# A change to a kernel

A Trainium2 kernel in Tile for eight cores. Each change is traced through the code before it is run; then its result is given, and at the end why.

## The inputs

From the reference program:

~~~python
D_MODEL = 1024
BATCH = 1
SEQ = 512
DEPTH = 2
GRID_W = 64
CTX_LEN = 256
NA_HEADS = 8
NA_HEAD_DIM = 64
NA_WIN_H = 8
NA_WIN_W = 16
DN_HEADS = 4
DN_HEAD_DIM = 128
DN_CONV = 5
DN_CHUNK = 64
FN_GROUPS = 4
FN_GROUP_DIM = 128
N_BRANCH = 3
MLP_HIDDEN = 4 * D_MODEL
ROPE_BASE = 10000.0
EPS = 1e-6
NA_W = NA_HEADS * NA_HEAD_DIM
DN_W = DN_HEADS * DN_HEAD_DIM
FN_W = FN_GROUPS * FN_GROUP_DIM
CTX_SIDE_W = 2 * NA_W + 2 * DN_W + 4 * DN_HEADS
IN_W = CTX_SIDE_W + NA_W + 2 * DN_W + FN_W + N_BRANCH * D_MODEL
SIDE_SIZES = (NA_W, NA_W, DN_W, DN_W, 2 * DN_HEADS, 2 * DN_HEADS)
REST_SIZES = (NA_W, DN_W, DN_W, FN_W, N_BRANCH * D_MODEL)
kernel_name = 'hybrid_na_deltanet_fnet_diffusion_block'
_drawn_inputs = setup_float32
def setup_float32(seed: int = 0) -> dict:
    key = jax.random.key(0)
    ks = jax.random.split(key, 24)
    f32 = jnp.float32
    d = D_MODEL
    nrm = lambda k, shape, s: jax.random.normal(k, shape, f32) * s
    a_init = jax.random.uniform(ks[0], (DEPTH, 2, DN_HEADS), f32, 1.0, 16.0)
    dt = jnp.exp(jax.random.uniform(ks[1], (DEPTH, 2, DN_HEADS), f32, math.log(1e-3), math.log(1e-1)))
    return {
        'x': nrm(ks[2], (BATCH, SEQ, d), 1.0),
        'c': nrm(ks[3], (BATCH, d), 1.0),
        'ctx': nrm(ks[4], (BATCH, CTX_LEN, d), 1.0),
        'c_ctx': nrm(ks[5], (d,), 1.0),
        'w_ada': nrm(ks[6], (DEPTH, d, 6 * d), 0.5 * d ** -0.5),
        'b_ada': nrm(ks[7], (DEPTH, 6 * d), 0.02),
        'norm1': 1.0 + nrm(ks[8], (DEPTH, d), 0.02),
        'w_in': nrm(ks[9], (DEPTH, d, IN_W), d ** -0.5),
        'conv_w': nrm(ks[10], (DEPTH, DN_CONV, 3 * DN_W), DN_CONV ** -0.5),
        'a_log': jnp.log(a_init),
        'dt_bias': dt + jnp.log(-jnp.expm1(-dt)),
        'dn_norm': 1.0 + nrm(ks[11], (DEPTH, DN_HEAD_DIM), 0.02),
        'rpb': nrm(ks[12], (DEPTH, NA_HEADS, 2 * NA_WIN_H - 1, 2 * NA_WIN_W - 1), 0.1),
        'w_na_o': nrm(ks[13], (DEPTH, NA_W, d), NA_W ** -0.5),
        'w_dn_o': nrm(ks[14], (DEPTH, DN_W, d), DN_W ** -0.5),
        'w_fn': nrm(ks[15], (DEPTH, FN_W, d), FN_W ** -0.5),
        'w_out': nrm(ks[16], (DEPTH, d, d), d ** -0.5),
        'norm2': 1.0 + nrm(ks[17], (DEPTH, d), 0.02),
        'w_mlp1': nrm(ks[18], (DEPTH, d, MLP_HIDDEN), d ** -0.5),
        'w_mlp2': nrm(ks[19], (DEPTH, MLP_HIDDEN, d), MLP_HIDDEN ** -0.5),
        'norm_f': 1.0 + nrm(ks[20], (d,), 0.02),
    }
def setup_float32(seed=0):
    import zlib
    import numpy as np
    out = dict(_drawn_inputs(seed))
    spreads = {}
    factors = {'norm1': 8.0, 'dn_norm': 8.0, 'rpb': 28.601, 'norm2': 4.918, 'norm_f': 8.287}
    for name, (base, spread) in spreads.items():
        noise = np.random.default_rng([zlib.crc32(name.encode()), seed]).standard_normal(out[name].shape)
        drawn = base * np.exp(spread * noise) if base else spread * noise
        out[name] = __import__('jax').numpy.asarray(drawn.astype(out[name].dtype))
    for name, factor in factors.items():
        out[name] = (out[name] * factor).astype(out[name].dtype)
    return out
def setup_inputs():
    return {k: jnp.asarray(v).astype(jnp.bfloat16) for k, v in setup_float32(0).items()}
~~~

## The kernel

This version passes the check below. Parts that the changes do not touch are left out, as marked.

~~~python
import numpy as np
import ml_dtypes
from contextlib import ExitStack
import concourse.bass as bass
import concourse.tile as tile
from concourse import mybir
from concourse.kernels.custom_comms.mesh import tile_mesh_reducescatter_device, tile_mesh_alltoall_device
F32 = mybir.dt.float32
I32 = mybir.dt.int32
BF = mybir.dt.bfloat16
FH = mybir.dt.float16
AF = mybir.ActivationFunctionType
ALU = mybir.AluOpType
AX = mybir.AxisListType.X
W8 = ("core_a", "core_b", "hbm")
G8 = [list(range(8))]
LAT, CTX, T = 512, 256, 768
NEG = -1.0e30
LVL = [1, 2, 4, 8, 16, 32, 64]
NF = [4, 5, 0, 1, 2, 3]
NB = [5, 4, 3, 2, 1, 0]
# ... lines 22 to 37 left out
def _consts():
    P = np.arange(128)
# ... lines 40 to 59 left out
    cs = np.stack([cos, sin], 0).transpose(2, 0, 1, 3)
# ... lines 61 to 63 left out
    def tdft(n):
        tt = np.arange(n)
# ... lines 66 to 81 left out
def kernel(tc, ins, outs):
# ... lines 83 to 96 left out
    with st:
# ... lines 98 to 100 left out
        sp = st.enter_context(tc.sbuf_pool(name="sp", bufs=2))
# ... lines 102 to 104 left out
        drp = st.enter_context(tc.tile_pool(name="drp", bufs=1, space=bass.MemoryType.DRAM))
        def PM(dt=F32, n=512):
            return pm.tile([128, n], dt, tag="pm", name="pm")
        def PF(dt=F32, n=512):
            return pf.tile([128, n], dt, tag="pf", name="pf")
        def ct(name, shape, dt=FH, pool=cp, tag=None):
            return pool.tile(shape, dt, name=name, tag=tag or name)
        dma = nc.sync.dma_start
        V, S_, G_, PE = nc.vector, nc.scalar, nc.gpsimd, nc.tensor
        rows0 = ct("rows0", [16, 128], BF)
        rows = ct("rows", [64, 128], BF)
        rows2 = ct("rows2", [64, 128], BF)
        identb = ct("identb", [128, 128], BF)
        wada = []
# ... lines 119 to 131 stand in the diff
              "g2": ("wC", 0, 128), "g0": ("wC", 128, 128), "g1": ("wC", 256, 128)}
        WSZ = {"wA": 464, "wB": 384, "wC": 384}
        WCOL = {"vab": ((448, None, 16), (384, 512 + pid * 64, 64)), "k": ((0, 1024 + hd, 128),), "q": ((128, 2576 + hd, 128),),
                "v": ((256, 1536 + hd, 128),), "na": ((0, 2064 + pid * 64, 64), (64, pid * 64, 64)), "fn": ((128, 3600 + hd, 128),),
                "z": ((256, 3088 + hd, 128),), "g0": ((128, 4112 + pid * 128, 128),), "g1": ((256, 5136 + pid * 128, 128),),
                "g2": ((0, 6160 + pid * 128, 128),)}
        def load_win(l, key):
            w = W[l]
            tn = WI[key][0]
            if tn not in w:
                w[tn] = wp.tile([128, 8, WSZ[tn]], BF, name="%s_%d" % (tn, l), tag=tn)
            wi = ins["w_in"][l].rearrange("(k p) n -> p k n", p=128)
            for dst, off, n in WCOL[key]:
                dma(out=w[tn][:, :, dst:dst + n], in_=wi[:, :, 2048:2064] if off is None else wi[:, :, bass.ds(off, n)])
        def load_mrg(l, hd_=False):
            w = W[l]
            t = w["wna"] = wp.tile([64, 8, 128], BF, name="wna%d" % l, tag="wna")
            if hd_:
                V.tensor_scalar(out=t[:, 0, 0:1], in0=mark["ap"][0:64], scalar1=0.0, scalar2=None, op0=ALU.mult)
            dma(out=t[:], in_=ins["w_na_o"][l].rearrange("(k p) n -> p k n", p=64))
            t = w["wdn"] = wp.tile([128, 4, 128], BF, name="wdn%d" % l, tag="wdn")
# ... lines 153 to 165 left out
        mark = {}
        def hold(dst):
            G_.tensor_scalar(out=dst, in0=mark["ap"], scalar1=0.0, scalar2=None, op0=ALU.mult)
        dma(out=rows0[0:8, :], in_=ins["c"].rearrange("o (k p) -> (o k) p", p=128))
        dma(out=rows0[8:16, :], in_=ins["c_ctx"].rearrange("(k p) -> k p", p=128))
        load_ada(0, 0)
        xin = ct("xin", [96, 1024], BF, pool=ap, tag="gate")
        S_.dma_start(out=identb[:], in_=inl("ident", BF)[:, :])
        S_.dma_start(out=xin[0:64, :], in_=ins["x"][0])
        dma(out=xin[64:96, :], in_=ins["ctx"][0])
        dma(out=rows[40:42, :], in_=ins["b_ada"][0, bass.ds(pid * 256, 256)].rearrange("(j p) -> j p", p=128))
        dma(out=rows[0:16, :], in_=ins["norm1"].rearrange("l (k p) -> (l k) p", p=128))
        dma(out=rows[42:46, :], in_=ins["b_ada"][0, bass.ds(2048 + pid * 512, 512)].rearrange("(j p) -> j p", p=128))
        dma(out=rows[46:48, :], in_=ins["b_ada"][1, bass.ds(pid * 256, 256)].rearrange("(j p) -> j p", p=128))
        dma(out=rows[48:52, :], in_=ins["b_ada"][1, bass.ds(2048 + pid * 512, 512)].rearrange("(j p) -> j p", p=128))
        dma(out=rows[16:32, :], in_=ins["norm2"].rearrange("l (k p) -> (l k) p", p=128))
        dma(out=rows[32:40, :], in_=ins["norm_f"].rearrange("(k p) -> k p", p=128))
        identf = ct("identf", [128, 128], F32)
        dma(out=identf[:], in_=inl("ident", F32)[:, :])
        load_win(0, "vab")
        load_win(0, "k")
        dma(out=rows2[0:2, :], in_=ins["dn_norm"])
# ... lines 188 to 192 left out
        identh = ct("identh", [128, 128])
        dma(out=identh[:], in_=inl("ident")[:, :])
        alog = ct("alog", [128, 2, 2], BF)
        dma(out=alog[:, 0, :], in_=ins["a_log"].rearrange("l d h -> (l d h)").partition_broadcast(128))
        dma(out=alog[:, 1, :], in_=ins["dt_bias"].rearrange("l d h -> (l d h)").partition_broadcast(128))
        def cj(name, shape, dt=FH):
            t = ct(name, shape, dt)
            src = inl(name, dt)
# ... lines 201 to 203 left out
        dma(out=hot[:], in_=inl("hot", F32)[bass.ds(pid * 128, 128), :, :])
        idj = cj("idj", [128, 2, 128])
# ... lines 206 to 213 left out
        rope = ct("rope", [128, 2, 4, 128])
# ... lines 215 to 217 left out
        def cj2(t, name):
            nd = len(t.shape)
            dma(out=t[:], in_=inl(name)[(bass.ds(jj * 128, 128),) + tuple(slice(None) for _ in range(nd - 1))])
        def load_bias(l):
            rp = drp.tile([64, 15, 128], BF, name="rp%d" % l)
            dma(out=rp[:, :, :], in_=zero[0:64, :].unsqueeze(1).to_broadcast([64, 15, 128]))
            dma(out=rp[:, :, 48:79], in_=ins["rpb"][l, 0].unsqueeze(0).to_broadcast([64, 15, 31]))
            bt = ct("bt%d" % l, [128, 16, 64], BF, tag="bt")
            G_.memset(bt[:], 0.0)
            src = rp[:, :, :]
            for par in range(2):
                skew = bass.AP(src.tensor, src.offset + 63, [[15 * 128 - 1, 64], [128, 15], [1, 64]])
                dma(out=bt[par * 64:par * 64 + 64, par:par + 15, :], in_=skew)
            V.tensor_tensor(out=bt[:], in0=bt[:], in1=wmask[:].unsqueeze(1).to_broadcast([128, 16, 64]), op=ALU.add)
            bias.append(bt)
        def loads(l):
            if l == 0:
                hold(rope[:, 0, 0, 0:1])
                cj2(rope, "rope")
                hold(lmask[:, 0, 0:1])
                cj2(lmask, "lmask")
                hold(wmask[:, 0:1])
                dma(out=wmask[:], in_=inl("wmask", BF)[:, :])
                hold(zero[:, 0:1])
# ... lines 242 to 249 stand in the diff
                dma(out=dftc[:], in_=inl("dftc")[:, :])
                hold(dftl[:, 0, 0, 0:1])
                cj2(dftl, "dftl")
                hold(dftx[:, 0, 0, 0:1])
                cj2(dftx, "dftx")
                hold(W[0]["wB"][:, 0, 256:257])
                load_win(0, "z")
                for key in ("g2", "g0", "g1"):
                    if key == "g2":
# ... lines 259 to 264 stand in the diff
                    if l == 0:
                        load_mrg(0, True)
                    yield
                    continue
                src, kk, n = {"wout": ("w_out", 8, 1024), "w1": ("w_mlp1", 8, 512), "w2": ("w_mlp2", 4, 1024)}[nm]
                W[l][nm] = wp.tile([128, kk, n], BF, name="%s_%d" % (nm, l), tag=nm)
                for c in range(4):
                    hold(W[l][nm][:, c * (kk // 4), 0:1])
                    load_wide(l, nm, src, kk, n, c)
                    if nm == "wout" or c % 2:
                        yield
        ones = ct("ones", [128, 128], BF)
        V.memset(ones[:], 1.0)
        tw = ct("tw", [128, 1], F32)
        S_.activation(tw[:], ones[:, 0:1], AF.Tanh)
        onesf = ct("onesf", [128, 128], F32)
        V.memset(onesf[:], 1.0)
        mhalf = ct("mhalf", [128, 8], F32)
        G_.memset(mhalf[:], -0.5)
        def rsqrt(out, in_, eps):
            pp, n = out.shape
            t = sp.tile([128, 8], F32, name="rsq", tag="rsq")[0:pp, 0:n]
            V.tensor_scalar(out=t, in0=in_, scalar1=eps, scalar2=None, op0=ALU.add)
            G_.tensor_tensor(out=out, in0=t, in1=mhalf[0:pp, 0:n], op=ALU.pow)
        def allgather(dst, src, pat="R p f -> S p R f"):
            with tc.collective(replica_groups=G8, shared_outs=[dst], sems=1) as cc:
                (rv,) = cc.sems
                inc = cc.remote_dma_broadcast_einops(dst, src, remote_sem=rv, repeat=pat)
# ... lines 293 to 295 left out
        def send(cc, i, dst, src, pat="R p f -> S p R f"):
            inc = cc.remote_dma_broadcast_einops(dst, src, remote_sem=cc.sems[i], repeat=pat)
            cc.wait_inc(cc.sems[i], inc, acquire=[dst])
        p = PM(BF, 128)
        PE.transpose(p[:, 0:16], rows0[:, :], identb[0:16, 0:16])
        sc = ct("sc", [128, 128], F32)
        V.tensor_copy(sc[:, 0:16], p[:, 0:16])
        th = ct("cth", [128, 16], F32)
        S_.activation(th[:], sc[:, 0:16], AF.Tanh, scale=0.5)
        V.scalar_tensor_tensor(out=th[:], in0=th[:], scalar=1.0, in1=sc[:, 0:16], op0=ALU.add, op1=ALU.mult)
        cs = ct("cs", [128, 2, 8])
        V.tensor_scalar(out=cs[:].rearrange("p v k -> p (v k)"), in0=th[:], scalar1=0.5, scalar2=None, op0=ALU.mult)
        p = PM(BF, 128)
        PE.transpose(p[:, 0:52], rows[0:52, :], identb[0:52, 0:52])
        V.tensor_copy(sc[:, 16:68], p[:, 0:52])
        nrm1 = sc[:, 16:32].rearrange("p (l k) -> p l k", l=2)
        nrm2 = sc[:, 32:48].rearrange("p (l k) -> p l k", l=2)
        nrmf = sc[:, 48:56]
        bada = sc[:, 56:68].rearrange("p (l j) -> p l j", l=2)
        dnw = sc[:, 68:70]
# ... lines 316 to 349 stand in the diff
            E.tensor_tensor(out=t[:], in0=identh[:].unsqueeze(1).unsqueeze(1).to_broadcast([128, 3, 5, 128]),
                            in1=cw[:, :, l, :].unsqueeze(3).to_broadcast([128, 3, 5, 128]), op=ALU.mult)
            dgs.append(t)
        nal = ct("nal", [128, 2], F32)
        dtb = ct("dtb", [128, 2], F32)
        def late_consts(src):
            z1 = ct("z1", [128, 1], F32)
            mark["ap"] = src
            hold(z1[:])
            p = PM(BF, 128)
            PE.transpose(p[:, 0:32], rows2[0:32, :], identb[0:32, 0:32])
            V.tensor_scalar(out=sc[:, 68:100], in0=p[:, 0:32], scalar1=z1[:], scalar2=None, op0=ALU.add)
            make_dg(0, V)
            V.tensor_scalar(out=dtb[:], in0=alog[:, 1, :], scalar1=z1[:], scalar2=None, op0=ALU.add)
            S_.activation(nal[:], alog[:, 0, :], AF.Exp, bias=z1[:])
            V.tensor_scalar(out=nal[:], in0=nal[:], scalar1=-1.0, scalar2=None, op0=ALU.mult)
        xo = ct("xo", [128, 8, 96], F32)
        p = PM(BF, 1024)
# ... lines 368 to 374 stand in the diff
        PC = [(0, 32, 0), (32, 64, 0), (64, 96, 1)]
        def spread(p, n):
            s1 = sp.tile([96, 1], F32, name="s1", tag="s1")[0:n]
            rsqrt(s1, p, 1024 * 1e-6)
            dg1 = sp.tile([96, 96], F32, name="dg1", tag="dg1", bufs=1)[0:n, 0:n]
            V.tensor_scalar(out=dg1, in0=identf[0:n, 0:n], scalar1=s1, scalar2=32.0, op0=ALU.mult, op1=ALU.mult)
            p = PM()
            PE.matmul(p[:, 0:n], lhsT=onesf[0:n, :], rhs=dg1, start=True, stop=True)
            return p[:, 0:n]
        def norm_stats(a, b, key):
            n = b - a
            sq = sp.tile([128, 8, 96], BF, name="sqx", tag="sqx", bufs=1)[:, :, 0:n]
            S_.activation(sq, xo[:, :, a:b], AF.Square)
            p = PM()
            for k in range(8):
                PE.matmul(p[0:n, 0:1], lhsT=sq[:, k, :], rhs=ones[:, 0:1], start=(k == 0), stop=(k == 7))
            return spread(p[0:n, 0:1], n)
        def h_piece(l, q, pc, hT, r, cc, i):
            A, B = mods[l]["AB%d" % q]
            a, b, v = PC[pc]
            xa = sp.tile([128, 8, 32], F32, name="xa", tag="xa")
            G_.tensor_tensor(out=xa[:], in0=xo[:, :, a:b], in1=A[:, v, :].unsqueeze(2).to_broadcast([128, 8, 32]), op=ALU.mult)
            ho = sp.tile([128, 8, 32], FH, name="ho", tag="ho")
# ... lines 398 to 403 left out
        ALLS = [(0, 512), (512, 256)]
        LATS = [(0, 512)]
# ... lines 406 to 411 left out
        def proj(hT, w, key, segs, P):
            tn, c0, m = WI[key]
            for t0, n in segs:
                p = P()
                for k in range(8):
                    PE.matmul(p[0:m, 0:n], lhsT=w[tn][:, k, c0:c0 + m], rhs=hsub(hT, k, t0, n), start=(k == 0), stop=(k == 7))
                yield p, t0, n
        def f3(a):
            return a.rearrange("p (m i) -> p m i", i=128)
        def layer(l, hT):
            w = W[l]
            last = l == 1
            segs = LATS if last else ALLS
            TT = 512 if last else T
            nch = TT // 128
            q0 = 2 if last else 0
            R = {}
            def dn():
                vT = ap.tile([64, T], FH, name="vT", tag="vT")
                abT = ap.tile([16, T], F32, name="abT", tag="sc3")
                cin, sil = {}, {}
                for key in ("k", "q", "v"):
                    t = cin[key] = ap.tile([128, 776], FH, name="cin" + key, tag="cin" + key)
# ... lines 435 to 453 stand in the diff
                    PE.transpose(pab[:, s * 16:s * 16 + 16], abT[:, n * 128:(n + 1) * 128], identf[0:16, 0:16])
                hp = sp.tile([128, 6, 2, 2, 8], F32, name="hp", tag="hp", bufs=1)
                pv = pab[:, 0:96].rearrange("p (s m e) -> p s m e", m=2, e=8)
                for b, dst, src in ((0, slice(0, 6), slice(0, 6)), (1, slice(0, 2), slice(1, None, -1)), (1, slice(2, 6), slice(5, 1, -1))):
                    nn = dst.stop - dst.start
                    V.tensor_tensor(out=hp[:, dst, :, b, :], in0=pv[:, src], in1=hot[:, b, :].unsqueeze(1).unsqueeze(1).to_broadcast([128, nn, 2, 8]), op=ALU.mult)
                abs_ = sp.tile([128, 6, 2], F32, name="abs", tag="abs")
                V.tensor_reduce(out=abs_[:].rearrange("p s m -> p (s m)"), in_=hp[:].rearrange("p s m b e -> p (s m) (b e)"), axis=AX, op=ALU.add)
                def st6(nm, shape=(6,)):
                    return sp.tile([128] + list(shape), F32, name=nm, tag=nm)
                beta, bth = st6("beta"), st6("bth")
                sx, na_, ey, u, y1, g = st6("sx"), st6("nabs"), st6("ey"), st6("lu"), st6("y1"), st6("g")
                def soft(i):
                    if i == 0:
                        S_.activation(bth[:], abs_[:, :, 1], AF.Tanh, scale=0.5)
                        V.tensor_scalar(out=beta[:], in0=bth[:], scalar1=0.5, scalar2=0.5, op0=ALU.mult, op1=ALU.add)
                        V.tensor_scalar(out=sx[:], in0=abs_[:, :, 0], scalar1=dtb[:, l:l + 1], scalar2=None, op0=ALU.add)
                        V.scalar_tensor_tensor(out=na_[:], in0=sx[:], scalar=-1.0, in1=sx[:], op0=ALU.mult, op1=ALU.min)
                        S_.activation(ey[:], na_[:], AF.Exp)
                        V.tensor_scalar(out=u[:], in0=ey[:], scalar1=-0.30685, scalar2=1.0, op0=ALU.mult, op1=ALU.add)
                        V.tensor_tensor(out=u[:], in0=u[:], in1=ey[:], op=ALU.mult)
                        V.tensor_scalar(out=y1[:], in0=ey[:], scalar1=1.0, scalar2=None, op0=ALU.add)
                    if 1 <= i <= 3:
                        eu = st6("eu")
# ... lines 478 to 501 stand in the diff
                V.tensor_tensor(out=gU[:], in0=ucum[:].unsqueeze(1).to_broadcast([128, 6, 128]), in1=g[:].unsqueeze(2).to_broadcast([128, 6, 128]), op=ALU.mult)
                pl = PM()
                PE.matmul(pl[:, 0:6], lhsT=ucum[:], rhs=g[:], start=True, stop=True)
                PE.matmul(pl[:, 6:12], lhsT=onesf[:], rhs=g[:], start=True, stop=True)
                cm = st6("cm", (12,))
                V.tensor_copy(cm[:], pl[:, 0:12])
                ed = st6("ed", (12,))
                S_.activation(ed[:], cm[:], AF.Exp)
                eg, dl = ed[:, 0:6], ed[:, 6:12]
                tail = st6("tail")
                V.tensor_tensor(out=tail[:], in0=cm[:, 6:12], in1=cm[:, 0:6], op=ALU.subtract)
                S_.activation(tail[:], tail[:], AF.Exp)
                nbt, bh, ncm = st6("nbt"), st6("bh"), st6("ncm")
# ... lines 515 to 517 left out
                dt_ = ap.tile([128, 6, 128], FH, name="dt_", tag="dt_")
                for gi in range(2):
                    p = PM()
                    PE.matmul(p[:, 0:384], lhsT=onesf[:], rhs=gU[:, gi * 3:gi * 3 + 3, :], start=True, stop=False)
                    PE.matmul(p[:, 0:384], lhsT=identb[:], rhs=negm[:].unsqueeze(1).to_broadcast([128, 3, 128]), start=False, stop=True)
                    for m in range(3):
# ... lines 524 to 553 stand in the diff
                eq = st6("eq")
                V.tensor_tensor(out=eq[:, q0:6], in0=rq[:, q0:6], in1=eg[:, q0:6], op=ALU.mult)
# ... lines 556 to 576 stand in the diff
                qT = ap.tile([128, 6, 128], FH, name="qT", tag="qT")
                p = PM(FH, 1024)
                for s in range(6):
                    PE.transpose(p[:, s * 128:(s + 1) * 128], kn[:, s, :], identh[:])
                S_.copy(kT[:], f3(p[:, 0:768]))
                mark["ap"] = kT[:, 0, 0:1]
                yield 1
                BT = ap.tile([128, 6, 128], FH, name="BT", tag="BT")
                BL = ap.tile([128, 7, 6, 128], FH, name="BL", tag="BL")
                X, XT, Y = [None] * 2, [None] * 2, [None] * 2
                idr = identh[:].unsqueeze(1).to_broadcast([128, 3, 128])
                def mask(s, gi, E):
                    E.tensor_tensor(out=BL[:, s, gi * 3:gi * 3 + 3], in0=BT[:, gi * 3:gi * 3 + 3], in1=lmask[:, s, :].unsqueeze(1).to_broadcast([128, 3, 128]), op=ALU.mult)
                for gi in range(2):
                    p = PM()
                    for m in range(3):
                        s = gi * 3 + m
                        PE.matmul(p[:, m * 128:(m + 1) * 128], lhsT=kT[:, s, :], rhs=kT[:, s, :], start=True, stop=True)
                    for m in range(3):
                        s = gi * 3 + m
                        V.scalar_tensor_tensor(out=BT[:, s, :], in0=p[:, m * 128:(m + 1) * 128], scalar=beta[:, s:s + 1], in1=dt_[:, s, :], op0=ALU.mult, op1=ALU.mult)
# ... lines 598 to 607 left out
                for gi in range(2):
                    p = PM()
                    for m in range(3):
                        PE.matmul(p[:, m * 128:(m + 1) * 128], lhsT=BL[:, 0, gi * 3 + m, :], rhs=identh[:], start=True, stop=True)
                    X[gi] = sp.tile([128, 3, 128], FH, name="X%d" % gi, tag="X%d" % gi)
                    XT[gi] = sp.tile([128, 3, 128], FH, name="XT%d" % gi, tag="XT%d" % gi)
                    V.tensor_tensor(out=X[gi][:], in0=idr, in1=f3(p[:, 0:384]), op=ALU.subtract)
                    V.tensor_tensor(out=XT[gi][:], in0=idr, in1=BL[:, 0, gi * 3:gi * 3 + 3], op=ALU.subtract)
                qkm = ap.tile([128, 6, 128], FH, name="qkm", tag="qkm")
                for lv in range(1, 7):
                    py = [None] * 2
                    for gi in range(2):
                        py[gi] = PM()
                        for m in range(3):
                            PE.matmul(py[gi][:, m * 128:(m + 1) * 128], lhsT=BL[:, lv, gi * 3 + m, :], rhs=X[gi][:, m, :], start=True, stop=True)
                        Y[gi] = sp.tile([128, 3, 128], FH, name="Y%d" % gi, tag="Y%d" % gi)
                        S_.mul(Y[gi][:], f3(py[gi][:, 0:384]), -1.0)
                    yield 1
                    for gi in range(2):
                        if lv < 6:
                            pp = PM()
                            for m in range(3):
                                PE.matmul(pp[:, m * 128:(m + 1) * 128], lhsT=XT[gi][:, m, :], rhs=Y[gi][:, m, :], start=True, stop=True)
                            X2 = sp.tile([128, 3, 128], FH, name="X%d" % gi, tag="X%d" % gi)
                            V.tensor_tensor(out=X2[:], in0=X[gi][:], in1=f3(pp[:, 0:384]), op=ALU.add)
# ... lines 633 to 641 stand in the diff
                    if lv in (2, 3):
                        gi = lv - 2
                        s0, s1 = max(gi * 3, q0), gi * 3 + 3
                        p = PM()
                        for s in range(s0, s1):
                            PE.matmul(p[:, (s - s0) * 128:(s - s0 + 1) * 128], lhsT=kT[:, s, :], rhs=qT[:, s, :], start=True, stop=True)
                        V.tensor_tensor(out=qkm[:, s0:s1], in0=f3(p[:, 0:(s1 - s0) * 128]), in1=dt_[:, s0:s1], op=ALU.mult)
                uu = ap.tile([128, 6, 128], FH, name="uu", tag="silk")
                wT = ap.tile([128, 6, 128], FH, name="wT", tag="silq")
                for gi in range(2):
                    p, p2 = PM(), PM()
                    for m in range(3):
                        s = gi * 3 + m
                        PE.matmul(p[:, m * 128:(m + 1) * 128], lhsT=XT[gi][:, m, :], rhs=qk["v"][:, s, :], start=True, stop=True)
                        PE.matmul(p2[:, m * 128:(m + 1) * 128], lhsT=kb[:, s, :], rhs=XT[gi][:, m, :], start=True, stop=True)
                    V.tensor_tensor(out=uu[:, gi * 3:gi * 3 + 3], in0=f3(p[:, 0:384]), in1=bh[:, gi * 3:gi * 3 + 3].unsqueeze(2).to_broadcast([128, 3, 128]), op=ALU.mult)
                    S_.copy(wT[:, gi * 3:gi * 3 + 3], f3(p2[:, 0:384]))
                yield 1
                osend = ap.tile([128, 3, 128], FH, name="osend", tag="osend")
# ... lines 661 to 667 stand in the diff
                        vn = uu[:, 0, :]
                    else:
                        p = PM()
                        PE.matmul(p[:, 0:128], lhsT=wT[:, s, :], rhs=Sb[:], start=True, stop=True)
                        vt = sp.tile([128, 128], FH, name="vn", tag="vn")
                        V.scalar_tensor_tensor(out=vt[:], in0=p[:, 0:128], scalar=nbt[:, s:s + 1], in1=uu[:, s, :], op0=ALU.mult, op1=ALU.add)
                        vn = vt[:]
# ... lines 675 to 688 stand in the diff
                        tl, ix = pos[s]
                        if s > 0:
                            PE.matmul(po[:, 0:128], lhsT=qT[:, s, :], rhs=Sb[:], start=True, stop=True)
                            to = sp.tile([128, 128], F32, name="to", tag="to")
                            S_.mul(to[:], po[:, 0:128], eq[:, s:s + 1])
                            V.scalar_tensor_tensor(out=tl[:, ix, :], in0=po[:, 128:256], scalar=rq[:, s:s + 1], in1=to[:], op0=ALU.mult, op1=ALU.add)
                        else:
                            V.tensor_scalar(out=tl[:, ix, :], in0=po[:, 128:256], scalar1=rq[:, s:s + 1], scalar2=None, op0=ALU.mult)
                    if s == 3:
# ... lines 698 to 704 stand in the diff
            def fill():
                qa = ap.tile([64, T], FH, name="qa", tag="qa")
                ka = ap.tile([64, T], FH, name="ka", tag="ka")
                for p, t0, n in proj(hT, w, "na", ALLS, PF):
                    S_.mul(qa[:, t0:t0 + n], p[0:64, 0:n], 0.125)
# ... lines 710 to 718 stand in the diff
                R["og"] = ap.tile([128, 8, 384], FH, name="og", tag="og")
                FW = 256 if last else 384
                R["coll"] = open_coll([R["nag"][:, :, 0:TT], R["fg"][:, :, 0:FW], R["og"][:, :, c0:384]], 3)
                R["cc"] = R["coll"].__enter__()
                vna = ap.tile([128, 6, 64], FH, name="vna", tag="vna")
                p = PF(FH, 1024)
                for n in range(6):
                    PE.transpose(p[:, n * 64:n * 64 + 64], R["vT"][:, n * 128:(n + 1) * 128], identh[0:64, 0:64])
                S_.copy(vna[:], p[:, 0:384].rearrange("p (n d) -> p n d", d=64))
                yield
                na = ap.tile([64, T], FH, name="nao", tag="nao")
                for n in range(nch):
# ... lines 731 to 738 left out
                    mx = sp.tile([128, 1], F32, name="mx", tag="mx")
                    V.tensor_reduce(out=mx[:], in_=scr, axis=AX, op=ALU.max, negate=True)
# ... lines 741 to 803 left out
            def gates():
                gate = R["gate"] = ap.tile([128, 3, T], FH, name="gate", tag="gate")
# ... lines 806 to 830 left out
            gate = R["gate"]
# ... lines 832 to 843 left out
            okeep, og = R["okeep"], R["og"]
# ... lines 845 to 854 left out
            on = ap.tile([128, 3, 128], FH, name="on", tag="cinq")
# ... lines 856 to 867 left out
            for t0, n in segs:
                V.scalar_tensor_tensor(out=acc[:, t0:t0 + n], in0=gate[:, 2, t0:t0 + n], scalar=1.0, in1=pfn[t0][:, 0:n], op0=ALU.add, op1=ALU.mult)
                tm = sp.tile([128, 512], F32, name="ytm", tag="ytm")
# ... lines 871 to 874 left out
            for t0, n in segs:
# ... lines 876 to 880 left out
                tm = sp.tile([128, 512], F32, name="ytm", tag="ytm")
# ... lines 882 to 889 left out
            for mh in range(2):
# ... lines 891 to 895 left out
                for a, b, v in ((0, 64, 0), (64, 96, 1))[:2 if not last else 1]:
                    tm = sp.tile([128, 4, 64], F32, name="gx", tag="nt")
# ... lines 898 to 901 left out
            h2 = new_h("h2")
# ... lines 903 to 931 left out
            def update(pc, cc=None, ci=0):
                a, b, v = PC[pc]
                tm = sp.tile([128, 8, 32], F32, name="g2x", tag="nt")
# ... lines 935 to 941 left out
                else:
                    xa = sp.tile([128, 8, 32], F32, name="xa", tag="xa")
                    G_.tensor_tensor(out=xa[:], in0=xo[:, :, a:b], in1=nrmf.unsqueeze(2).to_broadcast([128, 8, 32]), op=ALU.mult)
                    hf = sp.tile([128, 8, 32], BF, name="hf", tag="hf")
# ... lines 946 to 976 left out
        hT = new_h("hT")
# ... lines 978 to 984 left out
~~~

## The check

Each version is built for the chip and then run in the instruction-level simulator with its race detector on. The run must end, and the outputs must be finite and agree with the reference within bounds. A version can fail by a data race, a semaphore race, a deadlock, NaN or inf, wrong values, a read of memory that it has not written, or a refusal by the build. The simulator fills memory that was never written with NaN and refuses most reads of bytes that still belong to an earlier tile. Tile gives a tile its slot at its first write; tiles of one tag take their slots in the order in which the code first writes them, while other ready work may be reordered; a deadlock over slots is found when the kernel is built.

## Change 1, to the kernel above

~~~diff
--- before.py
+++ after.py
@@ -119,13 +119,16 @@
         W = [dict() for _ in range(2)]
         def ada_src(l):
             return ins["w_ada"][l].rearrange("(k p) n -> p k n", p=128)
-        ATAG = [("og", "fg", "BL"), ("og", "fg", "gate")]
+        ATAG = [("og", "fg", "BL"), ("ada0", "ada1", "ada2")]
+        big = []
         def load_ada(l, c):
-            t = ap.tile([128, 8, 256], BF, name="wada%d" % c, tag=ATAG[l][c])
+            if l == 1 and c == 0:
+                big.append(ap.tile([128, 3, 8, 256], BF, name="wadab", tag="h2"))
+            t = big[0][:, c] if l else ap.tile([128, 8, 256], BF, name="wada%d" % c, tag=ATAG[l][c])
             if c or l:
                 hold(t[:, 0, 0:1])
             off = pid * 256 if c == 0 else 2048 + pid * 512 + 256 * (c - 1)
-            dma(out=t[:], in_=ada_src(l)[:, :, bass.ds(off, 256)])
+            dma(out=t[:, :, :], in_=ada_src(l)[:, :, bass.ds(off, 256)])
             wada.append(t)
         WI = {"k": ("wA", 0, 128), "q": ("wA", 128, 128), "v": ("wA", 256, 128), "vab": ("wA", 384, 80),
               "na": ("wB", 0, 128), "fn": ("wB", 128, 128), "z": ("wB", 256, 128),
@@ -242,8 +245,6 @@
                 load_bias(0)
                 load_ada(0, 1)
                 load_ada(0, 2)
-                for c in range(3):
-                    load_ada(1, c)
                 hold(W[0]["wB"][:, 0, 128:129])
                 load_win(0, "fn")
                 hold(dftc[:, 0:1])
@@ -259,6 +260,8 @@
                         W[0]["wC"] = wp.tile([128, 8, 384], BF, name="wC_0", tag="wC")
                     hold(W[0]["wC"][:, 0, WI[key][1]:WI[key][1] + 1])
                     load_win(0, key)
+                for c in range(3):
+                    load_ada(1, c)
                 yield
             for nm in ("mrg", "wout", "w1", "w2"):
                 if nm == "mrg":
@@ -316,34 +319,47 @@
         cw = sc[:, 70:100].rearrange("p (q l t) -> p q l t", q=3, l=2)
         qsel = {"k": 1, "q": 0, "v": 2}
         mods = [dict(), dict()]
-        def cond(l, part):
-            nj, b0 = ((2, 0), (4, 2))[part]
+        def cond(parts):
             p = PF()
-            for j in range(nj):
-                wt = wada[3 * l + (0 if part == 0 else 1 + j // 2)]
-                for k in range(8):
-                    PE.matmul(p[:, 2 * j:2 * j + 2], lhsT=wt[:, k, (j % 2) * 128:(j % 2 + 1) * 128], rhs=cs[:, :, k], start=(k == 0), stop=(k == 7))
-            m = ct("mpay%d%d" % (l, part), [128, nj, 2], F32)
-            V.tensor_tensor(out=m[:], in0=p[:, 0:2 * nj].rearrange("p (j v) -> p j v", v=2), in1=bada[:, l, b0:b0 + nj].unsqueeze(2).to_broadcast([128, nj, 2]), op=ALU.add)
-            g = ct("mods%d%d" % (l, part), [128, 8, 2 * nj], F32)
+            tot = sum((2, 4)[part] for _, part in parts)
+            m = ct("mpay%d%d" % parts[0], [128, tot, 2], F32)
+            o = 0
+            for l, part in parts:
+                nj, b0 = ((2, 0), (4, 2))[part]
+                for j in range(nj):
+                    wt = wada[3 * l + (0 if part == 0 else 1 + j // 2)]
+                    c = 2 * (o + j)
+                    for k in range(8):
+                        PE.matmul(p[:, c:c + 2], lhsT=wt[:, k, (j % 2) * 128:(j % 2 + 1) * 128], rhs=cs[:, :, k], start=(k == 0), stop=(k == 7))
+                V.tensor_tensor(out=m[:, o:o + nj], in0=p[:, 2 * o:2 * (o + nj)].rearrange("p (j v) -> p j v", v=2), in1=bada[:, l, b0:b0 + nj].unsqueeze(2).to_broadcast([128, nj, 2]), op=ALU.add)
+                o += nj
+            g = ct("mods%d%d" % parts[0], [128, 8, 2 * tot], F32)
             allgather(g[:], m[:].rearrange("p j v -> p (j v)"))
-            mv = g[:].rearrange("p r (j v) -> p (r j) v", v=2)
-            def AB(q, b, a, nrm):
-                A = ct("A%d%d" % (q, l), [128, 2, 8], F32)
-                B = ct("B%d%d" % (q, l), [128, 2, 8], F32)
-                for v in range(2):
-                    V.scalar_tensor_tensor(out=A[:, v, :], in0=mv[:, a:a + 8, v], scalar=1.0, in1=nrm[:, l, :], op0=ALU.add, op1=ALU.mult)
-                    V.tensor_copy(B[:, v, :], mv[:, b:b + 8, v])
-                mods[l]["AB%d" % q] = (A, B)
-            if part == 0:
-                AB(0, 0, 8, nrm1)
-            else:
-                AB(1, 8, 16, nrm2)
-                for q, o, f in ((0, 0, 0.5), (1, 24, 1.0)):
-                    gt = ct("G%d%d" % (q, l), [128, 2, 8], F32)
+            o = 0
+            for l, part in parts:
+                nj = (2, 4)[part]
+                def pick(chunk, v):
+                    view = g[:, :, 2 * o:2 * (o + nj)].rearrange("p r (j v) -> p r j v", v=2)
+                    return view[:, chunk // nj:(chunk + 8) // nj, :, v]
+                def r8(a):
+                    return a.rearrange("p (r j) -> p r j", j=nj)
+                def AB(q, b, a, nrm):
+                    A = ct("A%d%d" % (q, l), [128, 2, 8], F32)
+                    B = ct("B%d%d" % (q, l), [128, 2, 8], F32)
                     for v in range(2):
-                        V.tensor_scalar(out=gt[:, v, :], in0=mv[:, o:o + 8, v], scalar1=f, scalar2=None, op0=ALU.mult)
-                    mods[l]["G%d" % q] = gt
+                        V.scalar_tensor_tensor(out=r8(A[:, v, :]), in0=pick(a, v), scalar=1.0, in1=r8(nrm[:, l, :]), op0=ALU.add, op1=ALU.mult)
+                        V.tensor_copy(r8(B[:, v, :]), pick(b, v))
+                    mods[l]["AB%d" % q] = (A, B)
+                if part == 0:
+                    AB(0, 0, 8, nrm1)
+                else:
+                    AB(1, 8, 16, nrm2)
+                    for q, b, f in ((0, 0, 0.5), (1, 24, 1.0)):
+                        gt = ct("G%d%d" % (q, l), [128, 2, 8], F32)
+                        for v in range(2):
+                            V.tensor_scalar(out=r8(gt[:, v, :]), in0=pick(b, v), scalar1=f, scalar2=None, op0=ALU.mult)
+                        mods[l]["G%d" % q] = gt
+                o += nj
         dgs = []
         def make_dg(l, E):
             t = ct("dg%d" % l, [128, 3, 5, 128], tag="dg")
@@ -368,7 +384,7 @@
         for k in range(8):
             PE.transpose(p[:, k * 96:k * 96 + 96], xin[:, k * 128:(k + 1) * 128], identb[0:96, 0:96])
         S_.copy(xo[:], p[:, 0:768].rearrange("p (k t) -> p k t", t=96))
-        cond(0, 0)
+        cond([(0, 0)])
         xsq = sp.tile([96, 1024], BF, name="xsq", tag="ytm")
         ss0 = sp.tile([96, 1], F32, name="ss0", tag="s1")
         S_.activation(xsq[:], xin[:], AF.Square, accum_out=ss0[:])
@@ -435,19 +451,64 @@
                     for z0 in (0, 514, 516, 774):
                         G_.memset(t[:, z0:z0 + 2], 0.0)
                 mark["ap"] = hT[:, 2, 0, 0, 0:1]
-                for seg in ALLS:
-                    for key in ("vab", "k", "q", "v"):
-                        if last and key == "q" and seg[0]:
-                            continue
-                        for p, t0, n in proj(hT, w, key, [seg], PM):
-                            if key == "vab":
-                                V.tensor_copy(abT[:, t0:t0 + n], p[64:80, 0:n])
-                                S_.copy(vT[:, t0:t0 + n], p[0:64, 0:n])
-                            else:
-                                o = 2 if t0 == 0 else 518
-                                (V.tensor_copy if key != "k" else S_.copy)(cin[key][:, o:o + n], p[:, 0:n])
-                    yield 0
+                yield 0
+                def pj(key, seg):
+                    if last and key == "q" and seg[0]:
+                        return
+                    for p, t0, n in proj(hT, w, key, [seg], PM):
+                        if key == "vab":
+                            V.tensor_copy(abT[:, t0:t0 + n], p[64:80, 0:n])
+                            S_.copy(vT[:, t0:t0 + n], p[0:64, 0:n])
+                        else:
+                            o = 2 if t0 == 0 else 518
+                            (V.tensor_copy if key != "k" else S_.copy)(cin[key][:, o:o + n], p[:, 0:n])
+                dg = dgs[l]
+                def conv(key, seg):
+                    t0, n = seg
+                    if t0 == 0:
+                        sil[key] = ap.tile([128, T], FH, name="sil" + key, tag="sil" + key)
+                    elif last and key == "q":
+                        return
+                    t = sil[key]
+                    o = 0 if t0 == 0 else 516
+                    p = PM()
+                    for tp in range(5):
+                        PE.matmul(p[:, 0:n], lhsT=dg[:, qsel[key], tp, :], rhs=cin[key][:, o + tp:o + tp + n], start=(tp == 0), stop=(tp == 4))
+                    tt = sp.tile([128, 512], FH, name="tnh", tag="ytm")
+                    S_.activation(tt[:, 0:n], p[:, 0:n], AF.Tanh, scale=0.5)
+                    V.scalar_tensor_tensor(out=t[:, t0:t0 + n], in0=tt[:, 0:n], scalar=1.0, in1=p[:, 0:n], op0=ALU.add, op1=ALU.mult)
+                    mark["ap"] = t[:, t0:t0 + 1]
+                qk = {}
+                def tok(key):
+                    t = qk[key] = ap.tile([128, 6, 128], FH, name="tm" + key, tag="cin" + key)
+                    for gi in range(2):
+                        s0 = max(gi * 3, q0 if key == "q" else 0)
+                        s1 = gi * 3 + 3
+                        p = PM()
+                        for s in range(s0, s1):
+                            m = s - s0
+                            PE.matmul(p[:, m * 128:(m + 1) * 128], lhsT=sil[key][:, NF[s] * 128:NF[s] * 128 + 128], rhs=idj[:, 0, :], start=True, stop=False)
+                            PE.matmul(p[:, m * 128:(m + 1) * 128], lhsT=sil[key][:, NB[s] * 128:NB[s] * 128 + 128], rhs=idj[:, 1, :], start=False, stop=True)
+                        S_.copy(t[:, s0:s1, :], f3(p[:, 0:(s1 - s0) * 128]))
+                        mark["ap"] = t[:, s0, 0:1]
+                hv = lambda a: a.rearrange("p n (a f) -> p (n a) f", f=64)
+                def rot(key, E):
+                    t1 = ap.tile([128, 4, 128], FH, name="rt1" + key, tag={"k": "kT", "q": "kb"}[key])
+                    t2 = ap.tile([128, 4, 128], FH, name="rt2" + key, tag={"k": "qT", "q": "kt"}[key])
+                    src = qk[key][:, 2:6, :]
+                    E.tensor_tensor(out=t1[:], in0=src, in1=rope[:, 0], op=ALU.mult)
+                    for hf in range(2):
+                        E.tensor_tensor(out=hv(t2[:])[:, :, hf * 32:hf * 32 + 32], in0=hv(src)[:, :, 32 - hf * 32:64 - hf * 32],
+                                        in1=hv(rope[:, 1])[:, :, hf * 32:hf * 32 + 32], op=ALU.mult)
+                    E.tensor_tensor(out=src, in0=t1[:], in1=t2[:], op=ALU.add)
+                pj("k", ALLS[0])
+                pj("vab", ALLS[0])
+                pj("q", ALLS[0])
+                pj("k", ALLS[1])
+                pj("vab", ALLS[1])
                 R["vT"] = vT
+                conv("k", ALLS[0])
+                conv("k", ALLS[1])
                 pab = PM()
                 for s in range(6):
                     n = NF[s]
@@ -478,24 +539,27 @@
                         S_.activation(eu[:], u[:], AF.Exp, scale=-1.0)
                         V.tensor_tensor(out=eu[:], in0=eu[:], in1=y1[:], op=ALU.mult)
                         V.scalar_tensor_tensor(out=u[:], in0=eu[:], scalar=-1.0, in1=u[:], op0=ALU.add, op1=ALU.add)
-                si = 0
-                dg = dgs[l]
-                for key in ("k", "q", "v"):
-                    t = ap.tile([128, T], FH, name="sil" + key, tag="sil" + key)
-                    for t0, n in (LATS if (last and key == "q") else ALLS):
-                        o = 0 if t0 == 0 else 516
-                        p = PM()
-                        for tp in range(5):
-                            PE.matmul(p[:, 0:n], lhsT=dg[:, qsel[key], tp, :], rhs=cin[key][:, o + tp:o + tp + n], start=(tp == 0), stop=(tp == 4))
-                        tt = sp.tile([128, 512], FH, name="tnh", tag="ytm")
-                        S_.activation(tt[:, 0:n], p[:, 0:n], AF.Tanh, scale=0.5)
-                        V.scalar_tensor_tensor(out=t[:, t0:t0 + n], in0=tt[:, 0:n], scalar=1.0, in1=p[:, 0:n], op0=ALU.add, op1=ALU.mult)
-                        if si < 4:
-                            soft(si)
-                            si += 1
-                    sil[key] = t
-                    mark["ap"] = t[:, 0:1]
-                    yield 1
+                soft(0)
+                pj("v", ALLS[0])
+                soft(1)
+                tok("k")
+                soft(2)
+                ss = st6("ssn", (2, 6))
+                sq = ap.tile([128, 6, 128], FH, name="sqk", tag="BT")
+                V.tensor_tensor(out=sq[:], in0=qk["k"][:], in1=qk["k"][:], op=ALU.mult)
+                V.tensor_reduce(out=ss[:, 0, :], in_=sq[:], axis=AX, op=ALU.add)
+                rn = st6("rn", (2, 6))
+                rsqrt(rn[:, 0, :], ss[:, 0, :], 4e-6)
+                rot("k", V)
+                soft(3)
+                pj("q", ALLS[1])
+                pj("v", ALLS[1])
+                yield 1
+                conv("q", ALLS[0])
+                conv("q", ALLS[1])
+                yield 1
+                conv("v", ALLS[0])
+                conv("v", ALLS[1])
                 V.scalar_tensor_tensor(out=u[:], in0=sx[:], scalar=0.0, in1=u[:], op0=ALU.max, op1=ALU.add)
                 V.tensor_scalar(out=g[:], in0=u[:], scalar1=nal[:, l:l + 1], scalar2=None, op0=ALU.mult)
                 gU = ap.tile([128, 6, 128], F32, name="gU", tag="sc3")
@@ -524,30 +588,16 @@
                         sl = gi * 3 + m
                         S_.activation(dt_[:, sl, :], p[:, m * 128:(m + 1) * 128], AF.Exp, bias=ncm[:, sl:sl + 1])
                 yield 1
-                qk = {}
-                for key in ("k", "q", "v"):
-                    t = qk[key] = ap.tile([128, 6, 128], FH, name="tm" + key, tag="cin" + key)
-                    for gi in range(2):
-                        s0 = max(gi * 3, q0 if key == "q" else 0)
-                        s1 = gi * 3 + 3
-                        p = PM()
-                        for s in range(s0, s1):
-                            m = s - s0
-                            PE.matmul(p[:, m * 128:(m + 1) * 128], lhsT=sil[key][:, NF[s] * 128:NF[s] * 128 + 128], rhs=idj[:, 0, :], start=True, stop=False)
-                            PE.matmul(p[:, m * 128:(m + 1) * 128], lhsT=sil[key][:, NB[s] * 128:NB[s] * 128 + 128], rhs=idj[:, 1, :], start=False, stop=True)
-                        S_.copy(t[:, s0:s1, :], f3(p[:, 0:(s1 - s0) * 128]))
-                        mark["ap"] = t[:, s0, 0:1]
-                    yield 1
-                ss = st6("ssn", (2, 6))
-                sq = ap.tile([128, 6, 128], FH, name="sqk", tag="BT")
-                V.tensor_tensor(out=sq[:], in0=qk["k"][:], in1=qk["k"][:], op=ALU.mult)
-                V.tensor_reduce(out=ss[:, 0, :], in_=sq[:], axis=AX, op=ALU.add)
+                kn = ap.tile([128, 6, 128], FH, name="kn", tag="kn")
+                V.tensor_tensor(out=kn[:], in0=qk["k"][:], in1=rn[:, 0, :].unsqueeze(2).to_broadcast([128, 6, 128]), op=ALU.mult)
+                tok("q")
                 sq = ap.tile([128, 128], FH, name="sqq", tag="qkm")
                 for sl in range(q0, 6):
                     S_.activation(sq[:], qk["q"][:, sl, :], AF.Square, accum_out=ss[:, 1, sl:sl + 1])
-                rn = st6("rn", (2, 6))
-                rsqrt(rn[:, 0, :], ss[:, 0, :], 4e-6)
                 rsqrt(rn[:, 1, q0:6], ss[:, 1, q0:6], 4e-6)
+                rot("q", G_)
+                tok("v")
+                yield 1
                 rk = rn[:, 0, :]
                 rq = st6("rq")
                 V.tensor_scalar(out=rq[:, q0:6], in0=rn[:, 1, q0:6], scalar1=128.0 ** -0.5, scalar2=None, op0=ALU.mult)
@@ -556,21 +606,8 @@
                 ek = st6("ek", (2, 6))
                 V.tensor_tensor(out=ek[:, 0, :], in0=rk, in1=eg, op=ALU.mult)
                 V.tensor_tensor(out=ek[:, 1, :], in0=rk, in1=tail[:], op=ALU.mult)
-                hv = lambda a: a.rearrange("p n (a f) -> p (n a) f", f=64)
-                for key, E in (("k", V), ("q", G_)):
-                    t1 = ap.tile([128, 4, 128], FH, name="rt1" + key, tag={"k": "kT", "q": "kb"}[key])
-                    t2 = ap.tile([128, 4, 128], FH, name="rt2" + key, tag={"k": "qT", "q": "kt"}[key])
-                    src = qk[key][:, 2:6, :]
-                    E.tensor_tensor(out=t1[:], in0=src, in1=rope[:, 0], op=ALU.mult)
-                    for hf in range(2):
-                        E.tensor_tensor(out=hv(t2[:])[:, :, hf * 32:hf * 32 + 32], in0=hv(src)[:, :, 32 - hf * 32:64 - hf * 32],
-                                        in1=hv(rope[:, 1])[:, :, hf * 32:hf * 32 + 32], op=ALU.mult)
-                    E.tensor_tensor(out=src, in0=t1[:], in1=t2[:], op=ALU.add)
-                yield 1
-                kn = ap.tile([128, 6, 128], FH, name="kn", tag="kn")
                 kb = ap.tile([128, 6, 128], FH, name="kb", tag="kb")
                 kt = ap.tile([128, 6, 128], FH, name="kt", tag="kt")
-                V.tensor_tensor(out=kn[:], in0=qk["k"][:], in1=rk.unsqueeze(2).to_broadcast([128, 6, 128]), op=ALU.mult)
                 G_.tensor_tensor(out=kb[:], in0=qk["k"][:], in1=ek[:, 0, :].unsqueeze(2).to_broadcast([128, 6, 128]), op=ALU.mult)
                 G_.tensor_tensor(out=kt[:], in0=qk["k"][:], in1=ek[:, 1, :].unsqueeze(2).to_broadcast([128, 6, 128]), op=ALU.mult)
                 kT = ap.tile([128, 6, 128], FH, name="kT", tag="kT")
@@ -633,9 +670,10 @@
                             X[gi] = X2
                         ppt = PM()
                         for m in range(3):
-                            PE.matmul(ppt[:, m * 128:(m + 1) * 128], lhsT=Y[gi][:, m, :], rhs=XT[gi][:, m, :], start=True, stop=True)
+                            PE.matmul(ppt[:, m * 128:(m + 1) * 128], lhsT=identh[:], rhs=XT[gi][:, m, :], start=True, stop=False)
+                            PE.matmul(ppt[:, m * 128:(m + 1) * 128], lhsT=Y[gi][:, m, :], rhs=XT[gi][:, m, :], start=False, stop=True)
                         XT2 = sp.tile([128, 3, 128], FH, name="XT%d" % gi, tag="XT%d" % gi)
-                        V.tensor_tensor(out=XT2[:], in0=XT[gi][:], in1=f3(ppt[:, 0:384]), op=ALU.add)
+                        S_.copy(XT2[:], f3(ppt[:, 0:384]))
                         XT[gi] = XT2
                         mark["ap"] = XT2[:, 0, 0:1]
                     yield 1
@@ -661,7 +699,7 @@
                 okeep = ap.tile([128, 3, 128], F32, name="okeep", tag="okeep")
                 og = R["og"]
                 pos = {0: (osend, 0), 2: (osend, 1), 3: (osend, 2), 4: (okeep, 0), 5: (okeep, 1), 1: (okeep, 2)}
-                S, Sb = None, None
+                Sb = None
                 for s in range(6):
                     need = s >= q0
                     if s == 0:
@@ -675,14 +713,11 @@
                     if s < 5:
                         p = PM()
                         PE.matmul(p[:, 0:128], lhsT=kt[:, s, :], rhs=vn, start=True, stop=True)
-                        S2 = sp.tile([128, 128], F32, name="S", tag="S")
                         Sb2 = sp.tile([128, 128], FH, name="Sb", tag="Sb")
                         if s == 0:
                             V.tensor_copy(Sb2[:], p[:, 0:128])
-                            S_.copy(S2[:], p[:, 0:128])
                         else:
-                            V.scalar_tensor_tensor(out=Sb2[:], in0=S[:], scalar=dl[:, s:s + 1], in1=p[:, 0:128], op0=ALU.mult, op1=ALU.add)
-                            V.scalar_tensor_tensor(out=S2[:], in0=S[:], scalar=dl[:, s:s + 1], in1=p[:, 0:128], op0=ALU.mult, op1=ALU.add)
+                            V.scalar_tensor_tensor(out=Sb2[:], in0=Sb[:], scalar=dl[:, s:s + 1], in1=p[:, 0:128], op0=ALU.mult, op1=ALU.add)
                     if need:
                         po = PM()
                         PE.matmul(po[:, 128:256], lhsT=qkm[:, s, :], rhs=vn, start=True, stop=True)
@@ -698,7 +733,7 @@
                         c0 = 128 if last else 0
                         R["osend"] = (og[:, :, c0:384], osend[:].rearrange("p a d -> p (a d)")[:, c0:384])
                     if s < 5:
-                        S, Sb = S2, Sb2
+                        Sb = Sb2
                         mark["ap"] = Sb2[:, 0:1]
                     yield 1
                 R["okeep"] = okeep
@@ -710,9 +745,8 @@
                     V.tensor_copy(ka[:, t0:t0 + n], p[64:128, 0:n])
                     yield
                 if l == 0:
-                    for a in ((0, 1), (1, 0), (1, 1)):
-                        cond(*a)
-                        yield
+                    cond([(0, 1), (1, 0), (1, 1)])
+                    yield
                 c0 = 128 if last else 0
                 R["nag"] = ap.tile([64, 8, T], FH, name="nag", tag="h2")
                 R["fg"] = ap.tile([128, 8, 384], FH, name="fg", tag="fg")
~~~

### Trace

1. The hunks in order.
- `ATAG`/`load_ada`: the three layer-1 ada weights become one tile `wadab` [128,3,8,256] BF, tag `h2`, 12288 bytes a partition. The tags `og`, `fg`, `gate` lose a tenant each.
- `loads`: the `load_ada(1, c)` loop moves behind the wC loads, before the same `yield`.
- `cond`: takes a list of parts. One PF bank, one payload, one allgather, strided picks.
- `cond([(0, 0)])`: call form only.
- `dn`, projection part: one `yield 0` at the front, helpers `pj`, `conv`, `tok`, `rot`; k runs ahead of q and v.
- `soft` calls are spread out. k's sum of squares, `rn[:, 0]` and k rotation come earlier; `kn` moves before `tok("q")`.
- XT update: identity matmul plus product in PSUM, then `S_.copy`.
- State: the F32 `S` is dropped; recurrence runs on FH `Sb`.
- `fill`: three `cond` steps become one.

2. Indices of `wada`. The appends are (0,0), (0,1), (0,2), then (1,0), (1,1), (1,2), since the moved loop still follows `load_ada(0, 2)`. `wada[3 * l + ...]` reads 1, 2 for (0,1), 3 for (1,0), 4 and 5 for (1,1). For l=1, `big[0][:, c]` is a [128,8,256] view, so `wt[:, k, 0:128]` and `t[:, 0, 0:1]` are well formed. `ATAG[1]` names tags that need not exist, because the conditional never evaluates that branch for l=1.

3. Tag `h2`. Does `wadab` overlap `nag` or `h2`? `nag` [64,8,768] FH is 8·768·2 = 12288 bytes, equal to 3·8·256·2 = 12288, so the tag does not grow. First writes in code order: `wadab` by the hold in `loads(0)`; `nag` only after `cond([(0, 1), (1, 0), (1, 1)])` in `fill`. The last readers of `wadab` are that cond's matmuls, which precede `nag` on PE and in code. Writes from peers into `nag` go through `open_coll`, created after those reads. Whether `open_coll` gates peers is in a left-out line, and it did so for earlier tenants of `og` and `fg`; here the new release is one more dependency of the same kind.

4. Could the moved DMAs wait on something behind cond? Their holds read `mark["ap"]`, which at the first advance of `loads` is `hT[:, 2, 0, 0, 0:1]`, which depends on none of dn's work. The DMAs issued ahead (fn, dftc, dftl, dftx, z, g2, g0, g1) write fresh columns of wB and wC and the fresh tiles `dftc`, `dftl` and `dftx`. No edge leads back to PE work after cond.

5. `cond` arithmetic. tot = 4+2+4 = 10, so columns 0..19 of a 512-column bank. Offsets: (0,1) o=0, columns 0..7; (1,0) o=4, columns 8..11; (1,1) o=6, columns 12..19. Each group of eight matmuls closes before the next `start`. The Trainium skill's PSUM page says `first_mm` clears bits, not data, over the bank, so finished columns keep their sums. V reads of early columns against PE writes of later ones share a bank, and Tile serializes such pairs.
`pick(16, v)` with nj=4 takes ranks 4..5 (16//4 to 24//4) and j 0..3, index r·4+j = 16..23, as before. With nj=2, chunk 8 takes ranks 4..7, index 8..15. The inner loop was renamed to `b`, so the `o` captured by `pick` stays the part's offset until `o += nj`. `r8` shapes [128,2,4] or [128,4,2] match on both sides. The gathered tile is 8·20 floats, the sum of 8·8 + 8·4 + 8·8, so no space is added.

6. Projection order. k: `pj("k", ALLS[0])` writes 2..513, `pj("k", ALLS[1])` 518..773, with memsets at 0, 514, 516, 774. `conv("k", ALLS[0])` reads 0..515, the second 516..775; all written. `abT` has both segments before the six transposes. `vT` is complete before `R["vT"] = vT`. q: both pj calls precede both conv calls, and in the last layer the second of each returns; `tok("q")` then reads s=2..5, NF 0..3 and NB 3..0, inside 512. v: pj twice, then conv twice, then tok.
`tm` tiles take tag `cin` + key after that key's convs: no slot inversion.

7. Is `rope` written before `rot("k", V)`? The read now stands before any `yield 1`. Its writer is the first step of `loads(0)`. The driver is in left-out lines. The passing code sets `mark["ap"] = hT[...]` and overwrites it before its first `yield 1`, so that mark could serve only holds run at `yield 0`; this points to `loads` being stepped there. The new code keeps one `yield 0` right after that mark, ahead of `rot`. The question stays open only in the driver's unseen line.
`dg = dgs[l]` also moved up, but still after that yield; where `late_consts` is called is left out.

8. Slot `BL`. `wada2` of layer 0 has tag `BL` and is read by cond in `fill`; BL's first write comes in dn. Old `yield 1` count before BL: 3 + 1 + 3 + 1 + 1 = 9. New: after `pj("v", ALLS[1])`, after conv q, after dt_, after `tok("v")`, after kT: 5. `fill` reaches cond on its third advance (two `na` segments first). At one advance per `yield 1`, cond lands at the third, two ahead of BL. At one advance per two yields, `BL`'s first write would come first in code. The driver's ratio is left out; one to one fits the yield counts. `R["og"]` appears on the fourth advance, before dn reads it after the level loop's many yields.

9. Marks. At the first `yield 1` the mark is `qk["k"][:, 3, 0:1]`, written by tok and live until kb and kt. Then sil q column 512 (column 0 in the last layer), sil v column 512, tmv, kT. Each slot's next tenant (`wT` on `silq`, for example) comes long after the mark has moved on.

10. Norms and rotation. The multiply into `sqk` (tag BT) reads `qk["k"]` before `rot` rewrites columns 2..5, and `kn`, `kb`, `kt` read it after. q: the Square reads precede `rot("q", G_)`. In the last layer `rn[:, 1, 0:2]` is never written, and all readers slice `q0:6`. Temporaries: rt1k on kT, rt2k on qT, rt1q on kb, rt2q on kt, each before the real tile. GpSimd's operands in `rot` are SBUF only. `soft(0)` to `soft(3)` all run before the final `u` combination.

11. XT update. Per m: identity matmul with start=True sets bits on its 128 columns, then Y accumulates with start=False, both before the next m's start clears the bank's bits. Result is XT + Yᵀ·XT, in fp32, then rounded to FH as before. ScalarE reads PSUM and writes SBUF: legal.

12. State. s=0 copies PSUM into `Sb2`; s=1..4 computes `Sb`·dl + p with one PSUM input. `Sb` has two buffers; at s the new tile takes the slot of s−2, whose readers are earlier in code. `po` still reads the old `Sb`, reassigned only at the end of the trip. Four extra fp16 roundings, about 5e-4 relative each, are small beside bf16 inputs.

13. Weighing. No fault follows from the printed lines. Remaining risks, by order met: the driver's handling of `yield 0` for `rope` (a read of unwritten memory), then the advance ratio against `BL`, then a generator left undrained with fewer yields. The riskiest new access is cond's read of `wada2` in tag BL, closed by five `yield 1` before BL against the third advance of `fill`. The forecast is that this version should pass.

Verdict before the run: it passes the check (chance of passing: 79 in 100).

### Result

The version passed the check.

## Why change 1 passed

A near version read memory that it had not written, or went out of bounds:

~~~text
concourse.bass_interp.WorkerFailure: Worker process crashed during simulation: 1 (exit code 1), 2 (exit code 1), 3 (exit code 1), 4 (exit code 1), 5 (exit code 1), 6 (exit code 1), 8 (exit code 1)
Worker 1 raised RuntimeError: Attempt to read data for sbuf tensor rope_175 (id: 25) accessed memory that's uninitialized
(The other workers' errors are in this exception's `raised`, and on stderr.)
~~~

From that version to this one:

~~~diff
--- before.py
+++ after.py
@@ -452,4 +452,5 @@
                         G_.memset(t[:, z0:z0 + 2], 0.0)
                 mark["ap"] = hT[:, 2, 0, 0, 0:1]
+                yield 0
                 def pj(key, seg):
                     if last and key == "q" and seg[0]:
~~~

The change most easily breaks at `rot("k", V)`. It reads `rope[:, 0]` and `rope[:, 1]`, and it now stands before the first `yield 1` of `dn`. The printed writer of `rope` is in `loads(0)`: `hold(rope[:, 0, 0, 0:1])`, then `cj2(rope, "rope")`. `loads` is a generator, so those lines are issued only once the driver advances it, and the driver is left out.

The line that keeps it right is the lone `yield 0` after `mark["ap"] = hT[:, 2, 0, 0, 0:1]`. The near version differs by that line alone. There `dn` ran through the k rotation with no yield, and the simulator stopped at `rope_175`, "accessed memory that's uninitialized". The message names the tile, not the reader; the reader is likely `rot("k", V)`, the only printed `rope` read before a yield.

The rule follows from Tile's tracking of each tile's accesses as the code issues them, and the message agrees with it: Tile orders a read only after writes already issued, so a read coded ahead of its DMA gets no dependency on it.

In the kernel before the change, the two `yield 0` of the projection loop and many `yield 1` preceded the rotation. That one `yield 0` suffices here is shown by the pass; how the driver steps `loads` is not printed.

On a chip. No chip run of this version is shown, and a pass in the simulator leaves that open.

The trace in hindsight. Step 7 decided it: it put the `rope` question and found "one `yield 0` right after that mark, ahead of `rot`", which is what the near version lacks. It left the question open on the unseen driver; the pass settles it, and the near version's message confirms the danger.

The counts hold: 9 and 5 `yield 1` before `BL`, 20 columns in `cond`, 12288 bytes for `h2`.

Step 8 guessed the driver's ratio; the clean build settles that no slot deadlock arises. Step 3 rested on the left-out `open_coll`, and step 13's "generator left undrained" on the unseen driver. Step 13 named `BL` the riskiest access, whereas the near version's run points to `rope`.

To carry over. When work is moved ahead of a generator's yields, check for each constant it reads that the generator issuing that constant's load has been advanced before the new place of the read.
